# A change to a kernel

A Trainium2 kernel in raw Bass. Each change is traced through the code before it is run; then its result is given, and at the end why.

## The inputs

From the reference program:

~~~python
D_MODEL = 1024
BATCH = 1
SEQ = 256
DEPTH = 2
GRID_W = 64
CTX_LEN = 256
EPS = 1e-6
N_MOD = 6
MLA_HEADS = 4
Q_LORA = 256
KV_LORA = 128
QK_NOPE = 64
QK_ROPE = 32
V_HEAD = 64
MLA_WIDTH = MLA_HEADS * V_HEAD
MLA_SCALE = (QK_NOPE + QK_ROPE) ** -0.5
ROPE_THETA = 10000.0
Q_BLOCK = 128
SC_WIDTH = 256
SC_KERNEL = 3
SSD_HEADS = 8
SSD_HEAD_DIM = 64
SSD_WIDTH = SSD_HEADS * SSD_HEAD_DIM
SSD_GROUPS = 2
SSD_STATE = 64
SSD_CONV = 3
SSD_CHUNK = 128
SSD_GN = SSD_GROUPS * SSD_STATE
SSD_XBC = SSD_WIDTH + 2 * SSD_GN
D_MIX = MLA_WIDTH + SC_WIDTH + SSD_WIDTH
IN_MLA = Q_LORA + KV_LORA + QK_ROPE
IN_SC = 3 * SC_WIDTH
IN_SSD = SSD_WIDTH + SSD_XBC + 2 * SSD_HEADS
D_IN = IN_MLA + IN_SC + IN_SSD
D_FF = 4 * D_MODEL
HEAD_DIM = 64
PLE_DIM = 256
BLOCK = 128
N_MIXERS = 3
LN_EPS = 1e-5
DEEPNORM_ALPHA = (2 * DEPTH) ** 0.25
DEEPNORM_BETA = (8 * DEPTH) ** -0.25
A_GROUPS = ((128, 1), (512, 4), (2048, 16))
A_HEADS = D_MODEL // HEAD_DIM
A_WIDTH = A_HEADS * HEAD_DIM
def setup_inputs(seed=0):
    out = dict(first_inputs(seed))
    for name, value in second_inputs(seed + 1).items():
        if name != "x":
            out[name + "_2"] = value
    return out
def setup_inputs(seed=0):
    import zlib
    import numpy as np
    out = dict(_drawn_inputs(seed))
    spreads = {}
    factors = {'ctx': 4.209,
     'mla_q_norm': 8.0,
     'w_uq': 3.072,
     'mla_kv_norm': 8.0,
     'ssd_conv_b': 8.0,
     'ssd_d': 30.777,
     'b_sinks_2': 8.0,
     'ssd_a_log': 7.032,
     'ssd_dt_bias': 2.987,
     'ssd_norm': 3.229}
    for name, (base, spread) in spreads.items():
        noise = np.random.default_rng([zlib.crc32(name.encode()), seed]).standard_normal(out[name].shape)
        drawn = base * np.exp(spread * noise) if base else spread * noise
        out[name] = jnp.asarray(drawn.astype(out[name].dtype))
    for name, factor in factors.items():
        out[name] = (out[name] * factor).astype(out[name].dtype)
    return out
~~~

## The kernel

This version passes the check below. Parts that the changes do not touch are left out, as marked.

~~~python
import math
import numpy as np
import concourse.bass as bass
from concourse import mybir
F32 = mybir.dt.float32
F32R = mybir.dt.float32r
ALU = mybir.AluOpType
ACT = mybir.ActivationFunctionType
AX = mybir.AxisListType
P = 128
D = 1024
KC = D // P
SEQ = 256
T = 2 * SEQ
# ... lines 15 to 17 left out
LAYERS = 2
# ... lines 19 to 21 left out
MLA_HEADS, NOPE, ROPE, VH = 4, 64, 32, 64
# ... lines 23 to 25 left out
SSD_HEADS, STATE = 8, 64
CHUNKS = T // P
# ... lines 28 to 98 left out
    def tick(self, *keys):
        self.n += 1
        Signal.newest[0] = self
        for k in keys:
            self.mine[k] = self.n
        return self.sem, 1
    def at(self, key):
        return self.counts[key] if self.counts is not None else 1
class Waits:
    def __init__(self, engine):
        self.engine, self.reached = engine, {}
    def wait_ge(self, signal, value):
        if value > self.reached.get(signal.name, 0):
            self.reached[signal.name] = value
            self.engine.wait_ge(signal.sem, value)
class Unit:
    def __init__(self, kind, loads, n, key, id, blocks, x, t=None):
        self.kind, self.loads, self.n, self.key, self.id = kind, loads, n, key, id
# ... lines 117 to 122 left out
        self.alone = False
        self.bank = None
        self.halves = None
def build(nc, A, out, counts):
    signals = {}
    def signal(name):
        signals[name] = Signal(name, nc.alloc_semaphore(name), None if counts is None else counts[name])
        return signals[name]
    def so_far():
        s = Signal.newest[0]
        return (s, s.n) if s is not None else (s_gemm, 0)
# ... lines 134 to 146 left out
    s_cs_tok = signal("cs_tok")
    s_cst = signal("cst")
# ... lines 149 to 155 stand in the diff
    s_dve_chain = signal("dve_chain")
    s_e2 = signal("e2")
    s_ecs = signal("ecs")
    s_ee = signal("ee")
# ... lines 160 to 167 left out
    s_gt = signal("gt")
# ... lines 169 to 200 left out
    s_mla_y = signal("mla_y")
    s_mod_col = signal("mod_col")
    s_mod_row = signal("mod_row")
    s_mod_t = signal("mod_t")
# ... lines 205 to 239 left out
    s_ssd_gt = signal("ssd_gt")
    s_ssd_m = signal("ssd_m")
    s_ssd_row = signal("ssd_row")
    s_ssd_sq = signal("ssd_sq")
    s_ssd_st = signal("ssd_st")
    s_ssd_sum = signal("ssd_sum")
    s_ssd_tk = signal("ssd_tk")
    s_ssd_y = signal("ssd_y")
    s_ssd_yn = signal("ssd_yn")
    s_ssd_ys = signal("ssd_ys")
    s_st = signal("st")
# ... lines 251 to 263 left out
    s_xc = signal("xc")
# ... lines 265 to 268 left out
    s_xtk = signal("xtk")
# ... lines 270 to 277 left out
    def at(name, shape, offset, dt=F32):
        return nc.alloc_sbuf_tensor_at(name, shape, dt, offset=offset).ap()
# ... lines 280 to 286 left out
    def region(start, items):
        made = []
# ... lines 289 to 300 left out
    ident = place("ident_sb", [P, P])
# ... lines 302 to 316 left out
    modT = [place(f"modT{i}", [P, 48, 2]) for i in range(LAYERS)]
# ... lines 318 to 321 left out
    pick = place("pick", [P, 2])
    mrow = [place(f"mod_row{i}", [P, 256]) for i in range(3)]
# ... lines 324 to 328 left out
    eps_c = place("eps_c", [P, 2])
    small = place("small", [P, 192])
# ... lines 331 to 343 left out
    (M0, M1, EC0, EC1, E01, E11, GT), o = region(R3, [(n, [P, T]) for n in ("M0", "M1", "EC0", "EC1", "E01", "E11")] + [("GT", [P, 2, T])])
    (CTd, E00, E10, M2, M3, EC2, EC3), o = region(o, [("CTd", [P, 2, T])] + [(n, [P, T]) for n in ("E00", "E10", "M2", "M3", "EC2", "EC3")])
    assert o <= R4
    EE, MM_, EC = [[E00, E01], [E10, E11]], [M0, M1, M2, M3], [EC0, EC1, EC2, EC3]
    XW = {(0, 0): YM[:, 4], (0, 1): YM[:, 5], (1, 0): YM[:, 6], (1, 1): YM[:, 7], (2, 0): M2, (3, 1): M3}
    (XN0, H320, XN1, H321), o = region(R5, [(n, [P, 2, T]) for n in ("XN0", "H320", "XN1", "H321")])
    (SQ0, SQ1, ACC, RS), _ = region(R5 + 2 * size([P, KC, T]), [(n, [P, T]) for n in ("SQ0", "SQ1", "ACC", "RS")])
    (ZS, XC, dtT), o = region(R5, [("ZS", [P, 4, T]), ("XC", [P, 6, T]), ("dtT", [P, T])])
    TINY = ("XR", "AB", "EX", "DN", "RD", "Z1", "Z2", "PL", "DT", "LA", "CS", "DF", "WW", "AA", "NCS")
    tiny, o = region(o, [(n, [P, 4, 16]) for n in TINY])
    XR, AB, EX, DN, RD, Z1, Z2, PL, DT, LA, CS, DF, WW, AA, NCS = tiny
    (DEC,), U0 = region(o, [("DEC", [P, 4, 8])])
    (QC, CK, KR, GC, GB, CV0, CV1), o = region(U0, [("QC", [P, 2, T]), ("CK", [P, T]), ("KR", [P, T]), ("GC", [P, 2, T]), ("GB", [P, 2, T]), ("CV0", [P, T]), ("CV1", [P, T])])
    (XP0, XP1, TP), o = region(o, [("XP0", [P, 2, 258]), ("XP1", [P, 2, 258]), ("TP", [P, 2, 2, 258])])
    (Sin, ST, XTK), o = region(U0, [("Sin", [P, 4, 512]), ("ST", [P, 4, 512]), ("XTK", [P, 4, 640])])
# ... lines 359 to 379 left out
    banks = [nc.alloc_psum_tensor(f"bank{i}", [P, 512], F32).ap() for i in range(4)]
    wide = nc.alloc_psum_tensor("bank45", [P, 1024], F32).ap()
# ... lines 382 to 388 stand in the diff
    x_in = nc.alloc_semaphore("x_in")
    vec_in = nc.alloc_semaphore("vec_in")
# ... lines 391 to 394 left out
    units, steps = [], []
    def fm(w, rows, col, n, blocks, kind, key, x, t, between=None, more=()):
# ... lines 397 to 441 left out
    def lone_mod(l, m, bank=None):
        u = without_step(mod_units, l, m, m + 1)
        u.alone, u.bank = True, bank
# ... lines 445 to 484 left out
    def one_k(k):
# ... lines 486 to 488 left out
        for kind in kinds:
# ... lines 490 to 523 left out
    def gap_units(first, second):
        u0 = without_step(*first)
        made = [lone_mod(*fill.pop(0), 3 + n) for n in range(3)]
# ... lines 527 to 556 left out
    for l in range(LAYERS):
# ... lines 558 to 562 left out
        if l > 0:
            gap_end(made)
        steps.append(("mla_proj", l))
        att = [(l, h, sg) for h in range(MLA_HEADS) for sg in ((0, 1) if l == 0 else (1,))]
        for i in range(len(att) + 3):
# ... lines 568 to 574 stand in the diff
        for c in range(CHUNKS):
# ... lines 576 to 610 stand in the diff
        for u in made:
            steps.append(("mod_col", u))
        steps.append(("mod_fuse", l, "g1"))
        steps.append(("unit", u_out))
# ... lines 615 to 620 left out
        u0, u1, made = gap_units((ff1_unit, 0, 0), (ff1_unit, 0, 1))
# ... lines 622 to 635 left out
        u0, u1, made = gap_units((kv_unit, 1), (q_unit, 1)) if l == 0 else (None, None, [])
# ... lines 637 to 644 left out
        for kind, n in zip(("att2_first", "att2_second", "att2_turn", "att2_pv"), at_units):
# ... lines 646 to 648 left out
        for kind in kinds:
# ... lines 650 to 667 left out
        for kind in ("att2_pv", "att2_turn", "att2_first", "att2_second"):
# ... lines 669 to 718 left out
    for u in units:
        u.halves_next = 2 * sum(v.id <= u.id + 1 for v in split_units) - 1
        u.halves_ahead = u.halves_next + sum(v.id == u.id + 2 for v in split_units)
        if u.halves is not None:
# ... lines 723 to 728 stand in the diff
    mla_last = {l: (l, MLA_HEADS - 1, 1) for l in range(LAYERS)}
    mod_step = {st[1].key: n for n, st in enumerate(steps) if st[0] in ("unit", "mod_mm") and st[1].kind == "mod"}
# ... lines 731 to 740 left out
    def bc(ap, shape):
        return ap.broadcast_to(shape)
    def pair_of(h):
        return (h - 3) // 2 if h >= 3 and h % 2 == 1 else None
    def t_of(l):
        return ALL if l == 0 else X
    def parts(kind, l, which=None):
# ... lines 748 to 750 left out
    def part(i, kind, l, which, k, t):
        pair, t0 = parts(kind, l, which)
# ... lines 753 to 760 left out
        kind = u.x[0]
        if kind in ("h", "y", "f"):
# ... lines 763 to 842 left out
    def _(engine):
        pe = Waits(engine)
        readers = [()] * 8
        def acquire(b, *read_by):
            for signal, key in readers[b]:
                pe.wait_ge(signal, signal.at(key))
            readers[b] = read_by
            return banks[b]
        gemm_turn = [0]
        def next_bank(tag, *read_by):
            gemm_turn[0] += 1
            bank_of[tag] = gemm_turn[0] % 3
            return acquire(gemm_turn[0] % 3, *read_by)
# ... lines 856 to 871 left out
            return nc.tensor.matmul(o, wl, xh, start=False, stop=stop, skip_group_check=shared)
        pending, open_ = [], {}
# ... lines 874 to 879 stand in the diff
            if at_bank is None:
                b = next_bank(("mod_t", key), (s_mod_t, key))
            else:
                bank_of[("mod_t", key)] = at_bank
                b = acquire(at_bank, (s_mod_t, key))
            for j in range(2):
                ins = nc.tensor.matmul(b[:, 2 * j:2 * j + 2], mrow[mod_no[key] % 3][:, j * P:(j + 1) * P], pick, start=True, stop=True)
            ins.then_inc(*s_mod_col.tick(key))
# ... lines 888 to 893 stand in the diff
                    b = acquire(u.bank, (s_mod_row, u.key))
                pe.wait_ge(s_cs, s_cs.at(0))
# ... lines 896 to 900 left out
                                               start=turn == 0, stop=turn == 1)
                ins.then_inc(*s_gemm.tick(("blk", u.id, 0)))
# ... lines 903 to 909 stand in the diff
                for half in halves:
                    s = (2 * u.sid + half) % HALF_SLOTS
                    pe.wait_ge(s_lo_ready, s_lo_ready.at(2 * u.sid + half))
                    b = next_bank((u.id, half), (s_pj, (u.key[0], 2 * u.key[1] + half)))
# ... lines 914 to 1030 left out
        def mla_att(att, i):
# ... lines 1032 to 1039 left out
            if i < len(att):
# ... lines 1041 to 1045 left out
                for j in range(2):
                    b = acquire(3 + j, (s_mla_e, (att[i], j)))
                    q0 = sg * SEQ + j * P
                    nc.tensor.matmul(b[:, 0:nk], QT[0:QK, h, q0:q0 + P], KT[0:QK, h, 0:nk], start=True, stop=True)\
                        .then_inc(*s_mla_s.tick((att[i], j)))
            if i > 2:
# ... lines 1052 to 1054 left out
                for kt in range(nt):
                    pe.wait_ge(s_mla_pt, s_mla_pt.at((att[i - 3], 1)))
                    ins = nc.tensor.matmul(b[:, 0:SEQ], VV[:, kt, (h // 2) * P:(h // 2) * P + P], PT[(i - 3) % 2][:, kt, :],
                                    start=kt == 0, stop=kt == nt - 1)
                ins.then_inc(*s_mla_o.tick(att[i - 3]))
# ... lines 1060 to 1065 left out
        def ssd_cs(l):
# ... lines 1067 to 1076 left out
                                CS[:, :, 8 * d:8 * d + 8], start=True, stop=True)
            ins.then_inc(*s_ssd_a.tick((l, "last")))
            b = acquire(7, (s_cst_lo, l))
# ... lines 1080 to 1092 stand in the diff
                b = acquire(5 + 2 * g, (s_gt, (l, g)))
                r = slice(64 * g, 64 * g + 64)
                for c in range(CHUNKS):
                    ins = nc.tensor.matmul(b[:, c * P:(c + 1) * P], XC[r, 4, c * P:(c + 1) * P], XC[r, 5, c * P:(c + 1) * P],
                                    start=True, stop=True)
                ins.then_inc(*s_ssd_gt.tick((l, g)))
        def ssd_state(l, c):
# ... lines 1100 to 1106 left out
            ins.then_inc(*s_ssd_st.tick((l, c)))
        def ssd_head(l, h):
            cc = range(CHUNKS) if l == 0 else range(2, 4)
            t0 = cc[0] * P
            n = len(cc) * P
            if h < SSD_HEADS:
                pe.wait_ge(s_sel, s_sel.at(0))
                pe.wait_ge(s_cst_lo, s_cst_lo.at(l))
                b = acquire(6, (s_ecs, (l, h)))
                rows_ = sel_r[0:48].rearrange("p a b -> p (a b)")[:, 256 * h + 64:256 * h + 192]
                nc.tensor.matmul(b[:, 0:n], rows_, CST[0:48, t0:T], start=True, stop=True).then_inc(*s_ssd_row.tick((l, h)))
                for d in (0, 1):
                    b = acquire(3 + d, (s_ee, (l, h, d)))
                    nc.tensor.matmul(b[:, 0:n], sel_r[0:48, 2 * h + d, :], CST[0:48, t0:T], start=True, stop=False)
                    nc.tensor.matmul(b[:, 0:n].rearrange("p (c t) -> p c t", t=P), ident_r, bc(tri_neg_r[:, d:d + 1, :], [P, len(cc), P]),
                                     start=False, stop=True).then_inc(*s_ssd_row.tick((l, h, d)))
            p = pair_of(h)
            if p is not None:
# ... lines 1125 to 1131 stand in the diff
                    for w, of in ((XTK, MM_), (Sin, EC)):
                        for e in (0, 1):
                            f = 64 * (2 * p + e)
                            ins = nc.tensor.matmul(b[64 * e:64 * e + 64, c * P - t0:c * P - t0 + P], w[:, c, f:f + 64], of[(2 * p + e) % 4][:, ts_],
                                                   start=w is XTK, stop=w is Sin)
                ins.then_inc(*s_ssd_y.tick((l, p)))
            if h == 7:
                ssd_total(l, 0, acquire(6, (s_inv, ("ssd", l, 0))))
# ... lines 1140 to 1145 left out
        def ssd_out(l):
# ... lines 1147 to 1269 left out
        for st in steps:
# ... lines 1271 to 1282 left out
                init()
            elif kind == "init_x":
# ... lines 1285 to 1290 stand in the diff
                norm_sum(0, "mix", *args)
            elif kind == "rows":
# ... lines 1293 to 1336 left out
    def _(engine):
# ... lines 1338 to 1353 left out
        late = []
        def run_late():
            while late:
                late.pop(0)()
                act.wait_ge(*so_far())
# ... lines 1359 to 1598 left out
        def mla_proj(l):
# ... lines 1600 to 1608 left out
            for j in range(4):
                act.wait_ge(s_mla_v, s_mla_v.at((l, j)))
                f(VV[:, j, :], banks[(7, 3, 4, 5)[j]][:, 0:256], ACT.Copy).then_inc(*s_vv.tick((l, j)))
# ... lines 1612 to 1615 left out
        def mla_att(att, i):
            if 1 < i < len(att) + 2:
                nt = 4 if att[i - 2][2] else 2
                if i >= 4:
                    act.wait_ge(s_mla_o, s_mla_o.at(att[i - 4]))
                for j in (0, 1):
                    act.wait_ge(s_mla_t, s_mla_t.at((att[i - 2], j)))
                    f(PT[i % 2][:, 0:nt, j * P:(j + 1) * P], banks[5 + j][:, 0:nt * P].rearrange("p (k q) -> p k q", q=P),
                      ACT.Copy).then_inc(*s_mla_pt.tick((att[i - 2], j)))
            if i < len(att):
                nk = T if att[i][2] else SEQ
                for j in (0, 1):
                    act.wait_ge(s_mla_mx, s_mla_mx.at((att[i], j)))
                    c = 8 * (i % 2)
                    f(PR[i % 2][j][:, 0:nk], banks[3 + j][:, 0:nk], ACT.Exp, bias=small[:, c + 2 + j:c + 3 + j], scale=MLA_SCALE,
                      accum_out=small[:, c + 4 + j:c + 5 + j]).then_inc(*s_mla_e.tick((att[i], j)))
# ... lines 1632 to 1635 left out
        def ssd_cs(l):
            act.wait_ge(s_df, s_df.at(l))
            f(WW, DF, ACT.Exp).then_inc(*s_ww.tick(l))
            for d in (0, 1):
                r = slice(64 * d, 64 * d + 64)
                ins = f(DEC[r], banks[6][r, 32 * d:32 * d + 32].rearrange("p (c h) -> p c h", c=4), ACT.Exp)
# ... lines 1642 to 1654 stand in the diff
            lo, hi = slice(0, 64), slice(64, 128)
            to = {0: ((Sin, 1, lo), (ST, 0, hi)), 1: ((ST, 1, lo), (Sin, 0, hi)), 2: ((ST, 2, lo),), 3: ((ST, 3, hi),)}[c]
            for dst, at_, r in to:
                ins = f(dst[r, at_, :], b[r, :], ACT.Copy)
            ins.then_inc(*s_st.tick((l, c)))
        def ssd_head(l, h):
            cc = range(CHUNKS) if l == 0 else range(2, 4)
            t0 = cc[0] * P
            if h < SSD_HEADS:
                act.wait_ge(s_mla_y, s_mla_y.at(mla_last[l]))
                if h >= 4:
                    act.wait_ge(s_ssd_y, s_ssd_y.at((l, (h - 4) // 2)))
                act.wait_ge(s_ssd_row, s_ssd_row.at((l, h)))
                f(EC[h % 4][:, t0:T], banks[6][:, 0:T - t0], ACT.Exp).then_inc(*s_ecs.tick((l, h)))
                act.wait_ge(s_ncs, s_ncs.at(l))
                if h >= 2:
                    act.wait_ge(s_ssd_m, s_ssd_m.at((l, h - 2)))
                for d in (0, 1):
                    act.wait_ge(s_ssd_row, s_ssd_row.at((l, h, d)))
                    for c in cc:
                        ins = f(EE[d][h % 2][:, c * P:(c + 1) * P], banks[3 + d][:, c * P - t0:c * P - t0 + P], ACT.Exp,
                                bias=NCS[:, c, 8 * d + h:8 * d + h + 1])
                    ins.then_inc(*s_ee.tick((l, h, d)))
            if h == 6:
                square_ys(l, 0)
# ... lines 1680 to 1690 stand in the diff
                y_hi(l, 5)
        def square_ys(l, j):
            t0 = t_of(l)[0]
            act.wait_ge(s_gz, s_gz.at((l, j)))
            f(SQS[:, j, t0:T], YM[:, 4 + j, t0:T], ACT.Square, scale=2 * 256 ** -0.5).then_inc(*s_ssd_sq.tick((l, j)))
        def y_hi(l, k):
            t = t_of(l)
            sl = slice(t[0], t[1])
            f(hi_part("y", l, None, k, sl), YM[:, k, sl], ACT.Copy).then_inc(*s_yh.tick((l, k)))
# ... lines 1700 to 1707 stand in the diff
                act.wait_ge(s_ssd_yn, s_ssd_yn.at((l, k - 4)))
                y_hi(l, k)
        def att2_exp(ip, part):
# ... lines 1711 to 1714 left out
            for e in (0, 1):
                neg, total = att_col(ip, 1, e, part), att_col(ip, 2, e, part)
                p_ = att_p(ip, e)
                f(p_[:, a:a + n], p_[:, a:a + n], ACT.Exp, bias=small[:, neg:neg + 1], scale=SCALE,
                  accum_out=small[:, total:total + 1]).then_inc(*s_e2.tick((ip, part, e)))
            if i == 1 and part == 1:
                sink = att_col(ip, 4)
                act.wait_ge(s_sk2, s_sk2.at(ip))
                f(small[:, sink:sink + 4], small[:, sink:sink + 4], ACT.Exp).then_inc(*s_e2.tick((ip, "sink")))
        def att2_turn(ip):
# ... lines 1725 to 1729 left out
            if i == 0:
                for n in (0, 1):
                    for e in (0, 1):
                        act.wait_ge(s_t2, s_t2.at((ip, n, e)))
                        f(APT[:, e, 512 * n:512 * n + 512], banks[3 + 3 * e + n], ACT.Copy).then_inc(*s_pt2.tick((ip, n, e)))
                act.wait_ge(s_t2, s_t2.at((ip, 2, 0)))
                f(APT[:, :, 1024:1152], banks[5][:, 0:SEQ].rearrange("p (e q) -> p e q", e=2), ACT.Copy).then_inc(*s_pt2.tick((ip, 2, 0)))
# ... lines 1737 to 1745 left out
        for st in steps:
# ... lines 1747 to 1770 left out
            elif kind == "consts":
# ... lines 1772 to 1775 left out
                f(sel_r[0:48], sel[0:48], ACT.Copy).then_inc(*s_sel.tick(0))
# ... lines 1777 to 1792 left out
            elif kind == "ssd_tok":
                ssd_tok(*args)
            elif kind == "ssd_state":
                ssd_state(*args)
            elif kind == "ssd_head":
# ... lines 1798 to 1803 stand in the diff
                for k in range(KC):
                    act.wait_ge(s_x_new, s_x_new.at((1, "ffn", k)))
                    f(HA[:, k, :], XT[:, k, SEQ:T], ACT.Copy).then_inc(*s_x2_hi.tick((0, k)))
# ... lines 1807 to 1814 left out
            elif kind == "p_split":
                i = args[0]
                act.wait_ge(s_p_t, s_p_t.at(i))
                f(PH, banks[6].rearrange("p (k t) -> p k t", k=2), ACT.Copy).then_inc(*s_p_hi.tick(i))
            elif kind == "ln_sum":
                i = args[0]
                act.wait_ge(s_ln_total, s_ln_total.at((i, "mean")))
                f(SH[0][:, 0, :], banks[7][:, 0:SEQ], ACT.Copy, scale=1.0 / D).then_inc(*s_ln_stat.tick((i, "mean")))
# ... lines 1823 to 1825 left out
            elif kind == "ln":
# ... lines 1827 to 1829 left out
                for k in range(KC):
                    act.wait_ge(s_ln_v, s_ln_v.at((i, k)))
                    f(parts2("g2", i)[0][:, k, :], V32[:, k, :], ACT.Identity, bias=vec2(f"ln_b{i}", k)).then_inc(*s_g2_hi.tick((i, k)))
                for k in range(KC):
                    f(XT[:, k, SEQ:T], V32[:, k, :], ACT.Identity, bias=vec2(f"ln_b{i}", k)).then_inc(*s_ln_x.tick((i, k)))
# ... lines 1835 to 1841 left out
    def _(engine):
# ... lines 1843 to 1855 left out
        late = []
        def run_late():
            while late:
                late.pop(0)()
                dve.wait_ge(*so_far())
        def chain(ins):
            ins.then_inc(*s_dve_chain.tick(s_dve_chain.n))
            dve.wait_ge(*so_far())
# ... lines 1864 to 1905 left out
        def unit(u):
            splits(u.halves_next)
            dve.wait_ge(*so_far())
# ... lines 1909 to 1911 left out
            dve.wait_ge(*so_far())
            kind = u.kind
# ... lines 1914 to 1920 stand in the diff
                    b = bank(u, 1)
                    dve.wait_ge(s_u_out, s_u_out.at((l, "gc", 1)))
# ... lines 1923 to 1934 left out
                elif part in ("bc", "xs0", "xs1"):
                    for bi in (0, 1):
# ... lines 1937 to 1939 left out
                        if n >= 2:
                            dve.wait_ge(s_xc, s_xc.at(("n", n - 2)))
# ... lines 1942 to 1998 left out
            elif kind == "out2":
# ... lines 2000 to 2002 left out
                for bi in (0, 1):
                    m = 2 * j + bi
                    def add(i=i, m=m):
# ... lines 2006 to 2016 left out
            elif kind == "gate":
# ... lines 2018 to 2024 left out
                v.tensor_tensor(XT[:, m, SEQ:T], XT[:, m, SEQ:T], RR[j % 2], ALU.add).then_inc(*s_x2_new.tick((i, 2 * j), (i, 2 * j + 1)))
                if i == 0:
                    def part():
                        dve.wait_ge(s_x2_hi, s_x2_hi.at((1, 2 * j + 1)))
                        dve.wait_ge(s_x2_new, s_x2_new.at((0, 2 * j + 1)))
                        hi, lo = parts2("x2", 1)
                        rest(lo[:, m, :], XT[:, m, SEQ:T], hi[:, m, :], s_parts2.tick((1, 2 * j), (1, 2 * j + 1)))
                    late.append(part)
        def conv(l, name, j, blocks, src, dst, signal, key, s0=0):
# ... lines 2034 to 2042 left out
        flushed = set()
        def mod_flush(key):
            if key in flushed:
                return
# ... lines 2047 to 2053 stand in the diff
            a, n, last_key = {"mix": (0, 16, (l, 7)), "g1": (16, 8, (l, 11)), "ffn": (24, 16, (l, 19)), "g2": (40, 8, (l, 23))}[part]
            dve.wait_ge(s_mod_t, s_mod_t.at(last_key))
            m = modT[l][:, a:a + n, :]
            chain(v.tensor_tensor(m, m, bc(vec(l, "b_mod", a, n).unsqueeze(2), [P, n, 2]), ALU.add))
            if part in ("mix", "ffn"):
                g = vec(l, "g_pre_mix" if part == "mix" else "g_pre_ffn", 0, KC)
                v.scalar_tensor_tensor(out=fA, in0=modT[l][:, a + KC:a + 2 * KC, :], scalar=1.0, in1=bc(g.unsqueeze(2), [P, KC, 2]),
                                       op0=ALU.add, op1=ALU.mult).then_inc(*s_fused.tick((l, part), *((l, part, j) for j in range(4))))
            else:
                g = vec(l, "g_post_mix" if part == "g1" else "g_post_ffn", 0, KC)
                v.tensor_tensor(fG, m, bc(g.unsqueeze(2), [P, KC, 2]), ALU.mult).then_inc(*s_fused.tick((l, part)))
        def fuse_pair(j):
            dve.wait_ge(s_vt, s_vt.at(0))
            for key in ((0, j), (0, 4 + j)):
                dve.wait_ge(s_mod_t, s_mod_t.at(key))
# ... lines 2069 to 2074 left out
        def refine(key, src, h, tmp, eps):
# ... lines 2076 to 2078 left out
            v.scalar_tensor_tensor(out=h, in0=tmp, scalar=3.0, in1=h, op0=ALU.add, op1=ALU.mult).then_inc(*s_inv.tick(key))
# ... lines 2080 to 2220 left out
        def ssd_cs(l):
# ... lines 2222 to 2234 left out
            v.tensor_tensor(WW, WW, DT, ALU.mult).then_inc(*s_wd.tick(l))
            dve.wait_ge(s_cst, s_cst.at(l))
            v.tensor_tensor(CST[32:48, :], banks[7][0:16, :], CST[0:16, :].bitcast(F32), ALU.subtract).then_inc(*s_cst_lo.tick(l))
        def ssd_g(l):
# ... lines 2239 to 2286 stand in the diff
                v.scalar_tensor_tensor(out=YM[:, 4 + p, t0:T], in0=XC[:, p, t0:T], scalar=d_skip[:, l, p:p + 1],
                                       in1=banks[5 if p % 2 else 7][:, 0:T - t0], op0=ALU.mult, op1=ALU.add).then_inc(*s_ssd_ys.tick((l, p)))
# ... lines 2289 to 2298 stand in the diff
                v.scalar_tensor_tensor(out=y, in0=y, scalar=vec(l, "ssd_norm", j), in1=RSS[:, g, t0:T], op0=ALU.mult, op1=ALU.mult)\
                    .then_inc(*s_ssd_yn.tick((l, j)))
        def y_lo(l, k):
            t = t_of(l)
            sl = slice(t[0], t[1])
            dve.wait_ge(s_yh, s_yh.at((l, k)))
            rest(lo_part("y", l, None, k, sl), YM[:, k, sl], hi_part("y", l, None, k, sl), s_parts_y.tick((l, k)))
        def y_low(l, u):
            dve.wait_ge(s_ce, s_ce.at((l, 7)))
            for half in (0, 1):
                y_lo(l, 2 * half)
# ... lines 2310 to 2319 stand in the diff
            G = 3 if i == 0 else 1
            a, n = (0, G * P) if part == 0 else (G * P, G * SEQ)
# ... lines 2322 to 2327 left out
            for e in (0, 1):
# ... lines 2329 to 2333 left out
                v.tensor_tensor_reduce(out=att_p(ip, e)[:, a:a + n], in0=src[:, 0:n], in1=mask[:, a:a + n], scale=1.0, scalar=-3e38,
                                       op0=ALU.add, op1=ALU.max, accum_out=small[:, c:c + 1]).then_inc(*s_mx2.tick((ip, part, e)))
# ... lines 2336 to 2341 left out
            elif part == 1:
                for e in (0, 1):
                    cc = slice(c + 2 * e, c + 2 * e + 2)
# ... lines 2345 to 2354 left out
        def att2_scale(ip):
# ... lines 2356 to 2359 left out
            if i == 1:
                chain(v.tensor_tensor(small[:, total:total + 4], small[:, total:total + 4], small[:, sink:sink + 4], ALU.add))
                v.reciprocal(small[:, inv:inv + 4], small[:, total:total + 4]).then_inc(*s_p_inv.tick(ip))
# ... lines 2363 to 2370 left out
        def att2_y(ip):
# ... lines 2372 to 2380 left out
            def low():
                hi, lo = parts2("y2", i)
# ... lines 2383 to 2386 left out
        for at_step, st in enumerate(steps):
            kind, args = st[0], st[1:]
            dve.wait_ge(*so_far())
            if kind == "unit":
                unit(args[0])
            elif kind == "silu_c":
# ... lines 2393 to 2401 stand in the diff
            elif kind == "mod_col":
                mod_flush(args[0].key)
# ... lines 2404 to 2468 left out
            elif kind == "ln":
# ... lines 2470 to 2472 left out
                hi, lo = parts2("g2", i)
# ... lines 2474 to 2484 left out
    def _(engine):
# ... lines 2486 to 2490 left out
        nc.gpsimd.memset(small, 0.0).then_inc(*s_ones.tick(1))
# ... lines 2492 to 2499 left out
        for st in steps:
            kind, args = st[0], st[1:]
            pool.wait_ge(*so_far())
# ... lines 2503 to 2511 left out
            elif kind == "att2_second" and args[0][0] == 1:
                ip = args[0]
                pool.wait_ge(s_p_inv, s_p_inv.at(ip))
                for e in (0, 1):
                    for part, (a, n) in enumerate(((0, P), (P, SEQ))):
                        c = att_col(ip, 3, e, part)
# ... lines 2518 to 2536 stand in the diff
                pool.wait_ge(s_mla_y, s_mla_y.at(mla_last[l]))
                nc.gpsimd.memset(Sin[0:64, 0, :], 0.0)
                nc.gpsimd.memset(Sin[64:128, 1, :], 0.0).then_inc(*s_sin0.tick(l))
            elif kind == "ssd_head":
                l, h = args
                t0 = t_of(l)[0]
                if h < SSD_HEADS:
                    pool.wait_ge(s_ctd, s_ctd.at(l))
                    pool.wait_ge(s_ecs, s_ecs.at((l, h)))
                    nc.gpsimd.tensor_tensor(EC[h % 4][:, t0:T], CTd[:, h // 4, t0:T], EC[h % 4][:, t0:T], ALU.mult).then_inc(*s_ce.tick((l, h)))
                if 0 < h <= SSD_HEADS:
                    g = h - 1
                    pool.wait_ge(*so_far())
                    m = MM_[g % 4]
                    pool.wait_ge(s_gt, s_gt.at((l, 1)))
                    pool.wait_ge(s_ssd_m, s_ssd_m.at((l, g)))
                    nc.gpsimd.tensor_tensor(m[:, t0:T], m[:, t0:T], GT[:, g // 4, t0:T], ALU.mult).then_inc(*s_mg.tick((l, g)))
# ... lines 2554 to 2581 left out
~~~

## The check

Each version is built for the chip and then run in the instruction-level simulator with its race detector on. The run must end, and the outputs must be finite and agree with the reference within bounds. A version can fail by a data race, a semaphore race, a deadlock, NaN or inf, wrong values, a read of memory that it has not written, or a refusal by the build. The simulator fills memory that was never written with NaN and refuses most reads of bytes that still belong to an earlier tile. The race detector takes semaphore waits and drains, with what follows from them, as order. Queue order serves between TensorE's matmuls and transposes, except in the row-tile case below; on another engine it does not order a compute instruction's write after an earlier compute instruction's read, whatever the distance. It also counts as data races, when nothing orders them, two engines on one PSUM bank and 32-partition quadrant, reads included; two matmuls from different row tiles of one tiling mode into one bank and quadrant; and two Pool instructions in which different Q7 cores both read or both write the same 16 partitions, the cores being counted from each operand's start partition. A wait on an engine's compute instruction covers its earlier compute instructions. Most reads of SBUF or PSUM bytes last written under another tensor's name are refused, padding included.

## Change 1, to the kernel above

~~~diff
--- before.py
+++ after.py
@@ -149,7 +149,6 @@
     s_ncs = signal("ncs")
     s_mg = signal("mg")
     s_sin0 = signal("sin0")
-    s_rec_back = signal("rec_back")
     s_ctd = signal("ctd")
     s_dec = signal("dec")
     s_df = signal("df")
@@ -382,7 +381,7 @@
     banks += [wide[:, 0:512], wide[:, 512:1024]]
     wide_odd = nc.alloc_psum_tensor("bank67", [P, 1024], F32).ap()
     banks += [wide_odd[:, 0:512], wide_odd[:, 512:1024]]
-    bank_of = {}
+    bank_of, column_of = {}, {}
     raw_in = [nc.alloc_semaphore(f"raw_in{i}") for i in range(RAW_SLOTS)]
     consts_in = nc.alloc_semaphore("consts_in")
     rope_in = nc.alloc_semaphore("rope_in")
@@ -568,7 +567,8 @@
             steps.append(("mla_att", att, i))
             if i < MLA_FILLED:
                 filler(*FILL["mla"][l])
-        steps.append(("ssd_tok", l))
+            for n in {len(att) - 1: (0, 1), len(att): (2,), len(att) + 1: (3, 4)}.get(i, ()):
+                steps.append(("ssd_tok", l, n))
         steps.append(("ssd_head", l, 0))
         steps.append(("ssd_g", l))
         filler(*FILL["g"][l])
@@ -576,35 +576,39 @@
             steps.append(("ssd_state", l, c))
         filler(*FILL["head"][l])
         for h in range(1, SSD_HEADS):
-            if h == 2:
+            steps.append(("ssd_head", l, h))
+            if h == 1:
                 steps.append(("ssd_rec", l))
-            steps.append(("ssd_head", l, h))
             filler(*FILL["head"][l])
-        steps.append(("mod_flush",))
         def out_unit(i):
             fm(A["w_out"][l], 0, 256 * i, 256, two, "wout", (l, i), ("y", l), [t1] * 2)
         u_out = without_step(out_unit, 0)
         u_out.by_k, u_out.halves, u_out.first_half_done = True, (3, 4), None
         u_out.sid = next_sid() - 1
         made = [lone_mod(*fill.pop(0), (3, 7)[n]) for n in range(2 if l == 0 else 0)]
+        steps.append(("y_low", l, u_out))
         steps.append(("ssd_head", l, 8))
         steps.append(("split_hi", 2 * u_out.sid + 1))
+        steps.append(("ssd_head", l, 9))
+        steps.append(("one_k", u_out, 0))
+        steps.append(("one_k", u_out, 1))
         for u in made[:1]:
             steps.append(("mod_mm", u))
+        steps.append(("ssd_out", l))
+        steps.append(("scan_flush",))
+        for u in made[:1]:
             steps.append(("mod_row", u))
-        steps.append(("ssd_head", l, 9))
-        steps.append(("y_low", l, u_out))
-        steps.append(("ssd_out", l))
+        for k in (2, 3, 4):
+            steps.append(("one_k", u_out, k))
         for u in made[:1]:
             steps.append(("mod_pick", u))
-        for k in range(4):
-            steps.append(("one_k", u_out, k))
+        steps.append(("one_k", u_out, 5))
         for u in made[1:]:
             steps.append(("mod_mm", u))
         steps.append(("y_split", l))
         for u in made[1:]:
             steps.append(("mod_row", u))
-        for k in range(4, KC):
+        for k in (6, 7):
             steps.append(("one_k", u_out, k))
         for u in made[1:]:
             steps.append(("mod_pick", u))
@@ -723,6 +727,7 @@
             u.halves_next, u.halves_ahead = (2 * u.sid + n for n in u.halves)
     N_HALF = 2 * len(split_units)
     mods = [u.key for u in units if u.kind == "mod"]
+    lone = {u.key for u in units if u.alone}
     mod_no = {key: n for n, key in enumerate(mods)}
     last_win = {u.key[0]: u.id for u in units if u.kind == "win"}
     h_by_dve = {True: (2, 4, 6), False: (0, 1, 3, 5)}
@@ -874,6 +879,15 @@
         def mod_flush(left):
             while len(pending) > left:
                 mod_pick(pending.pop(0), None)
+        def scan_flush():
+            b = acquire(6, *((s_mod_t, key) for key in pending))
+            for n, key in enumerate(pending):
+                pe.wait_ge(s_mod_row, s_mod_row.at(key))
+                bank_of[("mod_t", key)], column_of[key] = 6, 4 * n
+                for j in range(2):
+                    ins = nc.tensor.matmul(b[:, 4 * n + 2 * j:4 * n + 2 * j + 2], mrow[mod_no[key] % 3][:, j * P:(j + 1) * P], pick, start=True, stop=True)
+            ins.then_inc(*s_mod_col.tick(*pending))
+            pending.clear()
         def mod_pick(key, at_bank):
             pe.wait_ge(s_mod_row, s_mod_row.at(key))
             pe.wait_ge(s_pick, s_pick.at(0))
@@ -888,6 +902,7 @@
         def unit(u, halves=(0, 1), only=None):
             if u.kind == "mod":
                 if u.bank is None:
+                    mod_flush(1)
                     b = next_bank((u.id, 0), (s_mod_row, u.key))
                 else:
                     bank_of[(u.id, 0)] = u.bank
@@ -903,7 +918,6 @@
                 if u.alone:
                     return
                 pending.append(u.key)
-                mod_flush(2)
                 return
             if u.kind == "proj":
                 (xh, xl), t_at = x_parts(u)
@@ -1080,13 +1094,13 @@
             for c in range(CHUNKS):
                 ins = nc.tensor.transpose(b[0:16, c * P:(c + 1) * P], CS[:, c, :], ident)
             ins.then_inc(*s_ssd_a.tick((l, "cst")))
-        def ssd_tok(l):
-            for n, j in enumerate((4, 0, 1, 2, 3)):
-                pe.wait_ge(s_xc, s_xc.at((l, j)))
-                b = acquire(5 + 2 * (n % 2), (s_xtk, (l, j)))
-                for c in range(CHUNKS):
-                    ins = nc.tensor.transpose(b[:, c * P:(c + 1) * P], XC[:, j, c * P:(c + 1) * P], ident)
-                ins.then_inc(*s_ssd_tk.tick((l, j)))
+        def ssd_tok(l, n):
+            j = (4, 0, 1, 2, 3)[n]
+            pe.wait_ge(s_xc, s_xc.at((l, j)))
+            b = next_bank(("tok", l, j), (s_xtk, (l, j)))
+            for c in range(CHUNKS):
+                ins = nc.tensor.transpose(b[:, c * P:(c + 1) * P], XC[:, j, c * P:(c + 1) * P], ident)
+            ins.then_inc(*s_ssd_tk.tick((l, j)))
         def ssd_g(l):
             pe.wait_ge(s_xc, s_xc.at((l, 5)))
             for g in (0, 1):
@@ -1125,7 +1139,6 @@
                 pe.wait_ge(s_mg, s_mg.at((l, 2 * p + 1)))
                 pe.wait_ge(s_ce, s_ce.at((l, 2 * p + 1)))
                 pe.wait_ge(s_rec, s_rec.at(l))
-                pe.wait_ge(s_rec_back, s_rec_back.at(l))
                 b = acquire(5 if p % 2 else 7, (s_ssd_ys, (l, p)))
                 for c in cc:
                     ts_ = slice(c * P, (c + 1) * P)
@@ -1285,6 +1298,8 @@
                 init_x()
             elif kind == "mod_flush":
                 mod_flush(0)
+            elif kind == "scan_flush":
+                scan_flush()
             elif kind == "norm_sum":
                 norm_sum(*args[:2])
             elif kind == "sum_part":
@@ -1642,13 +1657,13 @@
             ins.then_inc(*s_dec.tick(l))
             act.wait_ge(s_ssd_a, s_ssd_a.at((l, "cst")))
             f(CST[0:16, :], banks[7][0:16, :], ACT.Copy).then_inc(*s_cst.tick(l))
-        def ssd_tok(l):
+        def ssd_tok(l, n):
+            run_late()
+            j = (4, 0, 1, 2, 3)[n]
             act.wait_ge(s_sc, s_sc.at((l, 1)))
-            act.wait_ge(s_mla_y, s_mla_y.at(mla_last[l]))
-            for n, j in enumerate((4, 0, 1, 2, 3)):
-                act.wait_ge(s_ssd_tk, s_ssd_tk.at((l, j)))
-                f(XTK[:, :, j * P:(j + 1) * P], banks[5 + 2 * (n % 2)].rearrange("p (c f) -> p c f", c=4), ACT.Copy)\
-                    .then_inc(*s_xtk.tick((l, j)))
+            act.wait_ge(s_ssd_tk, s_ssd_tk.at((l, j)))
+            f(XTK[:, :, j * P:(j + 1) * P], banks[bank_of[("tok", l, j)]].rearrange("p (c f) -> p c f", c=4), ACT.Copy)\
+                .then_inc(*s_xtk.tick((l, j)))
         def ssd_state(l, c):
             act.wait_ge(s_ssd_st, s_ssd_st.at((l, c)))
             b = banks[(5, 7)[c % 2]]
@@ -1680,11 +1695,10 @@
                 square_ys(l, 1)
             elif h == 8:
                 half_root(s_ssd_sum, ("ssd", l, 0), banks[6][:, 0:T - t0], RSS[:, 0, t0:T], 0)
-                act.wait_ge(s_ssd_y, s_ssd_y.at((l, 2)))
-                for k in range(4):
-                    y_hi(l, k)
+                run_late()
                 square_ys(l, 2)
             elif h == 9:
+                square_ys(l, 3)
                 act.wait_ge(s_ssd_m, s_ssd_m.at((l, 7)))
                 act.wait_ge(s_ssd_yn, s_ssd_yn.at((l, 1)))
                 y_hi(l, 4)
@@ -1700,8 +1714,12 @@
         def ssd_out(l):
             t = t_of(l)
             sl = slice(t[0], t[1])
-            square_ys(l, 3)
             half_root(s_ssd_sum, ("ssd", l, 1), banks[4][:, 0:t[1] - t[0]], RSS[:, 1, sl], 0)
+        def y_low(l, u):
+            f(small[0:1, 60:61], small[0:1, 61:62], ACT.Abs_reciprocal_sqrt, bias=eps_c[0:1, 0:1])
+            act.wait_ge(s_ssd_y, s_ssd_y.at((l, 2)))
+            for k in range(4):
+                y_hi(l, k)
         def y_split(l):
             act.wait_ge(s_mg, s_mg.at((l, 7)))
             for k in (6, 7):
@@ -1798,6 +1816,8 @@
                 ssd_head(*args)
             elif kind == "ssd_out":
                 ssd_out(*args)
+            elif kind == "y_low":
+                y_low(*args)
             elif kind == "y_split":
                 y_split(*args)
             elif kind == "split2":
@@ -1914,7 +1934,7 @@
             if kind == "mod":
                 n = mod_no[u.key]
                 if n >= 2:
-                    late.append(lambda: mod_flush(mods[n - 2]))
+                    mod_flush(mods[n - 2])
             elif kind == "win":
                 l, part = u.key
                 if part == "val" and u.packed:
@@ -2047,7 +2067,8 @@
             flushed.add(key)
             l, i = key
             dve.wait_ge(s_mod_col, s_mod_col.at(key))
-            v.tensor_copy(modT[l][:, 2 * i:2 * i + 2, :], banks[bank_of[("mod_t", key)]][:, 0:4].rearrange("p (b c) -> p b c", b=2))\
+            o = column_of[key] if key in column_of else 0
+            v.tensor_copy(modT[l][:, 2 * i:2 * i + 2, :], banks[bank_of[("mod_t", key)]][:, o:o + 4].rearrange("p (b c) -> p b c", b=2))\
                 .then_inc(*s_mod_t.tick(key))
         def mod_fuse(l, part):
             dve.wait_ge(s_vt, s_vt.at(l))
@@ -2239,48 +2260,58 @@
             dve.wait_ge(s_mla_y, s_mla_y.at(mla_last[l]))
             dve.wait_ge(s_wd, s_wd.at(l))
             dve.wait_ge(s_xtk, s_xtk.at((l, 3)))
-            for c, d in XW:
+            def weigh(c, d):
                 v.tensor_tensor(XW[c, d].rearrange("p (h f) -> p h f", h=8), XTK[:, c, 0:512].rearrange("p (h f) -> p h f", h=8),
                                 bc(WW[:, c, 8 * d:8 * d + 8].unsqueeze(2), [P, 8, 64]), ALU.mult).then_inc(*s_xw.tick((l, c, d)))
+            for c, d in XW:
+                if c < 2:
+                    weigh(c, d)
+            for g in (0, 1):
+                dve.wait_ge(s_ssd_gt, s_ssd_gt.at((l, g)))
+                v.tensor_copy(GT[:, g, :], banks[5 + 2 * g]).then_inc(*s_gt.tick((l, g)))
+            for c, d in XW:
+                if c >= 2:
+                    weigh(c, d)
             dve.wait_ge(s_xc, s_xc.at((l, 5)))
             for g in (0, 1):
                 for d in (0, 1):
                     ins = v.tensor_copy(CTd[64 * d:64 * d + 64, g, :], XC[64 * g:64 * g + 64, 5, :])
             ins.then_inc(*s_ctd.tick(l))
-            for g in (0, 1):
-                dve.wait_ge(s_ssd_gt, s_ssd_gt.at((l, g)))
-                v.tensor_copy(GT[:, g, :], banks[5 + 2 * g]).then_inc(*s_gt.tick((l, g)))
         def ssd_rec(l):
             dve.wait_ge(s_dec, s_dec.at(l))
             dve.wait_ge(s_sin0, s_sin0.at(l))
-            r = slice(0, 64)
-            for a, b in ((1, 2), (2, 3)):
-                dve.wait_ge(s_st, s_st.at((l, a)))
+            lo, hi = slice(0, 64), slice(64, 128)
+            for n, (r, a, b) in enumerate(((lo, 1, 2), (hi, 0, 3), (lo, 2, 3), (hi, 3, 2))):
+                dve.wait_ge(s_st, s_st.at((l, max(a, 1))))
                 chain(v.tensor_tensor(Sin[r, b, :].rearrange("p (h d) -> p h d", h=8), Sin[r, a, :].rearrange("p (h d) -> p h d", h=8),
                                       bc(DEC[r, a, :].unsqueeze(2), [64, 8, 64]), ALU.mult))
                 ins = v.tensor_tensor(Sin[r, b, :], Sin[r, b, :], ST[r, a, :], ALU.add)
-                if b == 2:
+                if n < 3:
                     chain(ins)
                 else:
                     ins.then_inc(*s_rec.tick(l))
-        def ssd_head(l, h):
+        def ssd_m(l, g):
             cc = range(CHUNKS) if l == 0 else range(2, 4)
             t0 = cc[0] * P
-            if 0 < h <= SSD_HEADS:
-                g = h - 1
-                if g >= 4:
-                    dve.wait_ge(s_ssd_y, s_ssd_y.at((l, (g - 4) // 2)))
-                elif g >= 2:
-                    dve.wait_ge(s_ssd_st, s_ssd_st.at((l, 3)))
-                m = MM_[g % 4]
-                dve.wait_ge(s_ee, s_ee.at((l, g, 0)))
-                chain(v.tensor_tensor(m[:, t0:T].rearrange("p (c t) -> p c t", t=P), EE[0][g % 2][:, t0:T].rearrange("p (c t) -> p c t", t=P),
-                                      bc(DT[:, cc[0]:CHUNKS, g:g + 1], [P, len(cc), P]), ALU.mult))
-                dve.wait_ge(s_ee, s_ee.at((l, g, 1)))
-                for c in cc:
-                    ins = v.scalar_tensor_tensor(out=m[:, c * P:(c + 1) * P], in0=EE[1][g % 2][:, c * P:(c + 1) * P],
-                                                 scalar=DT[:, c, 8 + g:9 + g], in1=m[:, c * P:(c + 1) * P], op0=ALU.mult, op1=ALU.add)
-                ins.then_inc(*s_ssd_m.tick((l, g)))
+            if g >= 4:
+                dve.wait_ge(s_ssd_y, s_ssd_y.at((l, (g - 4) // 2)))
+            elif g >= 2:
+                dve.wait_ge(s_ssd_st, s_ssd_st.at((l, 3)))
+            m = MM_[g % 4]
+            dve.wait_ge(s_ee, s_ee.at((l, g, 0)))
+            chain(v.tensor_tensor(m[:, t0:T].rearrange("p (c t) -> p c t", t=P), EE[0][g % 2][:, t0:T].rearrange("p (c t) -> p c t", t=P),
+                                  bc(DT[:, cc[0]:CHUNKS, g:g + 1], [P, len(cc), P]), ALU.mult))
+            dve.wait_ge(s_ee, s_ee.at((l, g, 1)))
+            for c in cc:
+                ins = v.scalar_tensor_tensor(out=m[:, c * P:(c + 1) * P], in0=EE[1][g % 2][:, c * P:(c + 1) * P],
+                                             scalar=DT[:, c, 8 + g:9 + g], in1=m[:, c * P:(c + 1) * P], op0=ALU.mult, op1=ALU.add)
+            ins.then_inc(*s_ssd_m.tick((l, g)))
+        def ssd_head(l, h):
+            t0 = t_of(l)[0]
+            if 0 < h < SSD_HEADS:
+                ssd_m(l, h - 1)
+            if h == SSD_HEADS - 1:
+                ssd_m(l, h)
             p = pair_of(h)
             if p is not None:
                 dve.wait_ge(s_ssd_y, s_ssd_y.at((l, p)))
@@ -2289,10 +2320,14 @@
                 dve.wait_ge(s_ssd_ys, s_ssd_ys.at((l, p)))
                 v.tensor_tensor(YM[:, 4 + p, t0:T], YM[:, 4 + p, t0:T], ZS[:, p, t0:T], ALU.mult).then_inc(*s_gz.tick((l, p)))
             if h == 8:
-                ssd_norm(l, 0, banks[6])
-        def ssd_norm(l, g, b):
+                ssd_root(l, 0, banks[6])
+            elif h == 9:
+                ssd_scale(l, 0)
+        def ssd_root(l, g, b):
             t0 = t_of(l)[0]
             refine(("ssd", l, g), b[:, 0:T - t0], RSS[:, g, t0:T], SQS[:, 2 * g, t0:T], EPS)
+        def ssd_scale(l, g):
+            t0 = t_of(l)[0]
             dve.wait_ge(s_inv, s_inv.at(("ssd", l, g)))
             for j in (2 * g, 2 * g + 1):
                 y = YM[:, 4 + j, t0:T]
@@ -2310,10 +2345,13 @@
                 y_lo(l, 2 * half + 1)
                 splits(2 * u.sid + half)
         def ssd_out(l):
-            ssd_norm(l, 1, banks[4])
+            y_lo(l, 4)
+            y_lo(l, 5)
+            ssd_root(l, 1, banks[4])
+            ssd_scale(l, 1)
         def y_split(l):
             dve.wait_ge(s_ssd_yn, s_ssd_yn.at((l, 3)))
-            for k in range(4, KC):
+            for k in (6, 7):
                 y_lo(l, k)
         def att2_max(ip, part):
             i, p = ip
@@ -2393,9 +2431,9 @@
                 v.memset(cs, 0.0).then_inc(*s_cs_zero.tick(0))
                 engine.wait_ge(vec_in, 16 * (1 + len(VEC2)))
                 v.tensor_reduce(pick, ident.rearrange("p (q j) -> p j q", q=4)[:, 0:2, :], AX.X, ALU.add).then_inc(*s_pick.tick(0))
-            elif kind == "mod_flush":
+            elif kind in ("mod_flush", "scan_flush"):
                 for key in mods:
-                    if at_step > mod_step[key] and key not in flushed:
+                    if at_step > mod_step[key] and key not in flushed and key not in lone:
                         mod_flush(key)
             elif kind == "mod_fuse":
                 mod_fuse(*args)
@@ -2518,19 +2556,6 @@
                         p_ = att_p(ip, e)[:, a:a + n]
                         ins = nc.gpsimd.tensor_tensor(p_, p_, bc(small[:, c:c + 1], [P, n]), ALU.mult)
                 ins.then_inc(*s_p2_pool.tick(ip))
-            elif kind == "ssd_rec":
-                l = args[0]
-                pool.wait_ge(s_dec, s_dec.at(l))
-                pool.wait_ge(s_st, s_st.at((l, 1)))
-                r = slice(64, 128)
-                for a, b in ((0, 3), (3, 2)):
-                    pool.wait_ge(*so_far())
-                    nc.gpsimd.tensor_tensor(Sin[r, b, :].rearrange("p (h d) -> p h d", h=8), Sin[r, a, :].rearrange("p (h d) -> p h d", h=8),
-                                            bc(DEC[r, a, :].unsqueeze(2), [64, 8, 64]), ALU.mult).then_inc(*s_rec_back.tick((l, "decayed", a)))
-                    pool.wait_ge(s_rec_back, s_rec_back.at((l, "decayed", a)))
-                    pool.wait_ge(s_st, s_st.at((l, a)))
-                    nc.gpsimd.tensor_tensor(Sin[r, b, :], Sin[r, b, :], ST[r, a, :], ALU.add)\
-                        .then_inc(*s_rec_back.tick((l, "added", a), *([l] if a == 3 else [])))
             elif kind == "ssd_g":
                 l = args[0]
                 pool.wait_ge(s_sc, s_sc.at((l, 1)))
~~~

### Trace

1. Hunks in order.
 - `rec_back` signal dropped; `column_of` added.
 - Steps: `ssd_tok` split into five calls among the last `mla_att` steps. `ssd_rec` follows head 1. `y_low` moves before head 8, and `one_k` 0 and 1 before `mod_mm`. `scan_flush` replaces `mod_flush`.
 - `lone` set. PE: `scan_flush` on bank 6, `mod_flush(1)` before a mod unit, `ssd_tok` on rotating banks 0..2, `s_rec_back` wait gone.
 - ACT: `ssd_tok` without the `s_mla_y` wait; `y_hi` 0..3 moved to `y_low` after a dummy activation on `small[0:1, 60:62]`; `square_ys(l, 3)` at h 9.
 - DVE: immediate mod flush, column offset, GT copies between weighings, whole recurrence, `ssd_m` 7 in head 7, root and scale split, `y_lo` 4 and 5 in `ssd_out`.
 - Pool: `ssd_rec` block removed.

2. Token banks. Can `next_bank` block? The rotation around mod unit n is: pick n-2 on bank x, unit n on x+1. Tokens then take x+2 (reader `s_mod_row` n-1), x (`s_mod_t` n-2, flushed by DVE in unit n), and x+1 (`s_mod_row` n). The last is ACT late work, and ACT's `ssd_tok` starts with `run_late()` before waiting for `s_ssd_tk`. Token 3 reuses token 0's bank after `s_xtk` (l,4), which ACT ticked earlier. No cycle. PE is built before ACT, so `bank_of[("tok", l, j)]` exists.

3. XTK memory. U0 holds QC 1024, CK 512, KR 512, GC 1024, GB 1024 floats: 4096, equal to Sin plus ST. XTK (2560 floats) therefore lies over CV0, CV1, XP0, XP1 and part of TP, which are convolution scratch. Is that scratch finished at i = len(att)-1? ACT waits for `s_sc` (l,1) and `s_mla_mx` of the current attention item. That DVE instruction comes after the projection units, and PE's `acquire(3 + j, ...)` behind it waited for an earlier ACT `s_mla_e`, so earlier ACT and DVE work is covered. Lines 359 to 379 may place more buffers; they are left out. The dropped `s_mla_y` wait is still made by ACT in `ssd_head` 0, before the EC and ST writes.

4. Mod rotation. Unit n calls `mod_flush(1)` with pending [n-2, n-1], so n-2 is picked. DVE's immediate `mod_flush(mods[n-2])` waits for that pick, which needs only ACT's row n-2. The row slot n % 3 last held n-3, picked at unit n-1. No cycle in a run of ordinary units.

5. `scan_flush`. Pending keys k-1 and k go to columns 0:4 and 4:8 of bank 6. Each matmul is complete alone, so the repeated `start=True` clears only bits. The earlier bank 6 reader is `s_inv` (ssd, l, 0), ticked by DVE in head 8 after ACT's root. Made[0] = k+1 uses the row slot of k-2; made[1] = k+2 uses the slot of k-1, after the scan. DVE skips lone keys, which `mod_col` handles. If `pending` were empty, `ins` would be unbound. In layer 1 that depends on the left-out FILL table. Pending stays up to two deep after any ordinary mod unit, so nothing printed shows it empty.

6. GT and weighing. DVE does four XW products into YM 4..7, then GT from banks 5 and 7, then M2 and M3. PE's `ssd_state` needs bank 5 or 7 through `s_gt`, and `s_xw`. All have producers with no dependence on state. GT is written after `s_mla_y`.

7. Recurrence. The trips are (lo,1,2), (hi,0,3), (lo,2,3), (hi,3,2), with waits on st 1, 1, 2, 3. Sin lo 1 and ST hi 0 come from c=0; ST lo 1 and Sin hi 0 from c=1; ST lo 2 from c=2; ST hi 3 from c=3. Every source is covered. The hi direction matches the removed Pool equations and the lo direction DVE's earlier ones, `chain` separates dependent instructions, and the last ticks `s_rec`. DVE in order covers the rest, so PE's removed `s_rec_back` wait loses nothing. `s_sin0` was waited for.

8. `ssd_m` 7 in head 7. It needs `s_ssd_y` (l,1) and `s_ee` 7; ACT's EE 7 needs `s_ssd_m` 5. PE's head 7 row matmuls precede pair 2, which needs mg 5 and ce 5. Pool's mg 7 stays in head 8. No cycle.

9. Early `y_low`. Do the parts overwrite live data? The left-out part layout is suggested by the waits: eight hi parts over M0, M1, EC0, EC1, E01, E11, GT, and eight lo parts over CTd, E00, E10, M2, M3, EC2, EC3. Hi 0..3 then need pair 2 finished: `s_ssd_y` (l,2) is waited for. Lo 0 and 1 over CTd need `s_ce` 7: present. Lo 2 and 3 over E00 and E10 follow `ssd_m` 6 on DVE, with its per-step `so_far` wait making that an order rather than queue position. Lo 4 and 5 over M2 and M3 run in `ssd_out`, after head 9's `s_ssd_y` (l,3). Hi 4 and 5 keep `s_ssd_m` 7. Hi 6 and 7 keep `s_mg` 7.

10. Splits in `y_low`. DVE may wait for ACT's `split_hi` of half 2·sid+1, after ACT's head 8. ACT's head 8 needs `s_ssd_sum` 0 and `s_gz` 2, the latter ticked by DVE in head 7. Neither needs DVE work after `y_low`, so this closes.

11. Head 9. DVE does pair 3, ticks gz 3, then scales rows 0 and 1. ACT squares row 3, then waits for `s_ssd_yn` 1. DVE's scale needs only its own `s_inv`. PE's total for g=1 then has squares 2 and 3. DVE's `y_lo` 4 waits for ACT's hi 4, which needs yn 1, already ticked.

12. Dummy activation. Pool's `memset(small, 0.0)` wrote column 61 under its own name, long before; its input is 0 plus an eps bias, so the result is finite. The printed MLA columns stop at 13. `att_col` numbers are left out.

13. Weighing. No printed line shows a fault. The residual doubts are the left-out allocations beside XTK and a possible empty `pending` in layer 1. The riskiest new access is lo 0..3 over CTd, E00 and E10 before pair 3 is finished, closed by `dve.wait_ge(s_ce, s_ce.at((l, 7)))` and DVE's per-step `so_far` wait. The forecast is a pass.

Verdict before the run: it passes the check (chance of passing: 69 in 100).

### Result

The version passed the check.

## Why change 1 passed

A near version failed with a data race:

~~~text
PsumBankConflict: PSUM bank conflict (core 0): DVE READ(bank67) and the earlier PE WRITE(bank67) both use PSUM bank 6, partitions 0-31, and nothing orders them: the earlier instruction is PE instruction #1050 and engine DVE is only synchronized with PE instructions through #1048.
Prior Instruction I-2011 :  PE Matmult out=[dt.float32@bank67_set+6:[[1024, 128], [1, 2]]] in=[dt.float32@pick_85_set:[[2, 128], [1, 2]], dt.float32@mod_row2_88_set+128:[[256, 128], [1, 128]]] start_tensor_calc=True stop_tensor_calc=True tile_size=(128, 128) tile_position=(0, 0)  update:S[mod_col]++1
[cut]
~~~

From that version to this one:

~~~diff
--- before.py
+++ after.py
@@ -887,5 +887,5 @@
                 for j in range(2):
                     ins = nc.tensor.matmul(b[:, 4 * n + 2 * j:4 * n + 2 * j + 2], mrow[mod_no[key] % 3][:, j * P:(j + 1) * P], pick, start=True, stop=True)
-                ins.then_inc(*s_mod_col.tick(key))
+            ins.then_inc(*s_mod_col.tick(*pending))
             pending.clear()
         def mod_pick(key, at_bank):
~~~

The place that could most easily have broken is `scan_flush`, which puts the columns of all pending keys into one bank, bank 6. DVE then copies key by key: `dve.wait_ge(s_mod_col, s_mod_col.at(key))` precedes each `v.tensor_copy(modT[l]...)` from `banks[6]`. With one increment per key inside the loop, the wait for the first key covers PE only up to that key's second matmul, while the next key's matmuls still write bank 6. The near version did exactly that: the message has a DVE read of bank67 with PE synchronized through #1048, and PE #1050, a matmul that updates `mod_col`, unordered with it. Both use bank 6, partitions 0-31. Different columns do not help.

In this version `ins.then_inc(*s_mod_col.tick(*pending))` stands after the loop. `tick` raises the count once and stores the same value under every pending key, so the wait for any key is a wait for the last matmul of the group.

The deciding rule, that two engines on one PSUM bank and quadrant must be ordered whatever the columns, is in the message. The PSUM page of the Trainium skill states it for the chip too, where the collision raises an error and can return wrong data.

The trace in hindsight. The forecast was right, but step 5, which treats `scan_flush`, missed the deciding point. "Each matmul is complete alone" settles accumulation only; the trace never asks which count each key's DVE copy waits for while later keys are written to the same bank. Step 13 names lo 0..3 as the riskiest access, not this one. Step 9 rests on a part layout guessed from the waits, step 3 leaves the allocations of lines 359 to 379 open, and step 5 leaves an empty `pending` in layer 1 open. The pass settles these for the simulator: no race or foreign bytes were reported, and the build did not meet an unbound `ins`.

To carry over. When several results are gathered into one PSUM bank and quadrant and copied out one by one by another engine, check that the wait before the first copy already covers the last matmul into that bank and quadrant, not merely the one that wrote its columns, unless the later matmuls themselves wait for the copy.
